# A change to a kernel

A Trainium2 kernel in raw Bass. Each change is traced through the code before it is run; then its result is given, and at the end why.

## The inputs

From the reference program:

~~~python
D_MODEL = 1024
BATCH = 1
SEQ = 512
DEPTH = 1
N_HEADS = 8
HEAD_DIM = 64
ATTN_WIDTH = N_HEADS * HEAD_DIM
KV_RANK = 128
IDX_HEADS = 8
IDX_DIM = 64
TOPK_MAX = 256
Q_BLOCK = 128
CHUNK = 128
GMLP_GROUPS = 4
GMLP_GROUP_DIM = 128
GMLP_WIDTH = GMLP_GROUPS * GMLP_GROUP_DIM
NUM_BUCKETS = 32
MAX_DISTANCE = 128
N_GROUPS = 4
EXPERTS_PER_GROUP = 8
N_EXPERTS = N_GROUPS * EXPERTS_PER_GROUP
TOP_K_INNER = 2
D_FF_EXPERT = 256
EPS = 1e-6
IN_SIZES = (ATTN_WIDTH, KV_RANK, IDX_HEADS * IDX_DIM, IDX_DIM, IDX_HEADS, GMLP_WIDTH, GMLP_WIDTH, D_MODEL, D_MODEL)
IN_COLS = ATTN_WIDTH + KV_RANK + IDX_HEADS * IDX_DIM + IDX_DIM + IDX_HEADS + 2 * GMLP_WIDTH + 2 * D_MODEL
DEPTH_2 = 2
N_HEADS_2 = 16
ATTN_WIDTH_2 = N_HEADS_2 * HEAD_DIM
DILATED_PATTERNS = ((128, 1), (512, 4), (2048, 16))
N_GROUPS_2 = len(DILATED_PATTERNS)
FOX_Q_BLOCK = 128
ROT_DIM = HEAD_DIM // 4
ROPE_THETA = 500000.0
D_FF = -(-8 * D_MODEL // (3 * 256)) * 256
RMS_EPS = 1e-6
NEG_INF = -1e30
def setup_inputs(seed=0):
    out = dict(first_inputs(seed))
    for name, value in second_inputs(seed + 1).items():
        if name != "x":
            out[name + "_2"] = value
    return out
def setup_inputs(seed=0):
    import zlib
    import numpy as np
    out = dict(_drawn_inputs(seed))
    spreads = {}
    factors = {'kv_norm_g': 4.367,
     'ln_v_g': 8.0,
     'ln_v_b': 5.228,
     'b_spatial': 8.0,
     'norm1_g': 3.17,
     'router_expert_b': 2.69,
     'final_norm_g': 4.301,
     'a_norm_2': 8.0,
     'b_norm_2': 6.675,
     'final_norm_2': 7.146,
     'ffn_norm_2': 5.805}
    for name, (base, spread) in spreads.items():
        noise = np.random.default_rng([zlib.crc32(name.encode()), seed]).standard_normal(out[name].shape)
        drawn = base * np.exp(spread * noise) if base else spread * noise
        out[name] = __import__('jax').numpy.asarray(drawn.astype(out[name].dtype))
    for name, factor in factors.items():
        out[name] = (out[name] * factor).astype(out[name].dtype)
    return out
~~~

## The kernel

This version passes the check below. Parts that the changes do not touch are left out, as marked.

~~~python
import concourse.bass as bass
from concourse import mybir
from contextlib import ExitStack
F32 = mybir.dt.float32
F32R = mybir.dt.float32r
I32 = mybir.dt.int32
ALU = mybir.AluOpType
ACT = mybir.ActivationFunctionType
AXX = mybir.AxisListType.X
P = 128
T = 512
NT = T // P
# ... lines 13 to 33 left out
C_IDENT = 0
# ... lines 35 to 60 left out
def two_blocks_kernel(nc, a):
# ... lines 62 to 76 left out
    r12 = small("r12", [P, 2, NT])
# ... lines 78 to 174 left out
    both = at("both", AR + 26.75, [P, NT, NE], F32R)
# ... lines 176 to 186 left out
    w_first = at("w_first", AR + 32, [P, 3, 2048])
    w_ring = [at("w_ring0", AR, [P, 3, 2048]), at("w_ring1", AR + 56, [P, 3, 2048])]
    up_high = at("up_high", 45, [P, 2, KD, 2 * FE], F32R)
    up_low = at("up_low", 77, [P, 2, KD, 2 * FE], F32R)
    xg = at("xg", 29, [R, 2, D])
    xt = at("xt", AR + 24, [P, 2, KD, 2 * R], F32R)
    lower = at("lower", AR + 81, [R, 2 * FE])
    gated = at("gated", AR + 83, [R, 2 * FE])
    sg = at("sg", AR + 85, [R, FE])
    he = at("he", AR + 86, [R, FE])
    het = at("het", AR + 87, [P, 2, R])
    y_out = at("y_out", AR + 88, [R, 2, D])
    y_in = at("y_in", AR, [P, 2, NT, D])
    gw1 = at("gw1", AR + 32, [P, D])
    gw2 = at("gw2", AR + 64, [P, D])
    qk = at("qk", AR, [P, 8, HALF])
    dqT = at("dqT", AR + 16, [P, 4, T])
    dkT = at("dkT", AR + 24, [P, 4, T])
    o_st = at("o_st", AR + 32, [P, NT, HALF])
    dV = at("dV", AR + 64, [P, 2, NT, HALF])
    rot = at("rot", AR + 40, [P, 4, 4, 8, 8])
    dsc = at("dsc", AR + 48, [P, 3, T])
    dPT = at("dPT", AR + 54, [P, 3, T])
    og_b = [at("og_b0", AR + 44, [P, 2, HALF]), at("og_b1", AR + 60, [P, 2, HALF])]
    act_high = at("act_high", AR, [P, 8, T], F32R)
    act_low = at("act_low", AR + 16, [P, 8, T], F32R)
    silu = at("silu", AR + 32, [P, 2, T])
    gu = at("gu", AR + 36, [P, 2, T])
    fqT = [at("fqT0", AR, [P, 2, T]), at("fqT1", AR + 12, [P, 2, T])]
    fkT = [at("fkT0", AR + 4, [P, 2, T]), at("fkT1", AR + 16, [P, 2, T])]
    fV = [at("fV0", AR + 8, [P, NT, QUAD * DH]), at("fV1", AR + 20, [P, NT, QUAD * DH])]
    ncb = [at("ncb0", AR + 24, [P, QUAD, T]), at("ncb1", AR + 32, [P, QUAD, T])]
    o_high = at("o_high", AR + 40, [P, KD, T], F32R)
    o_low = at("o_low", AR + 56, [P, KD, T], F32R)
    fo_tok = at("fo_tok", AR + 72, [P, NT, QUAD * DH])
    fsc = at("fsc", AR + 76, [P, 3, T])
    fPT = at("fPT", AR + 82, [P, 2, T])
    fw_raw = at("fw_raw", AR + 40, [P, KD, 16])
    fw_split = at("fw_split", AR + 40.5, [P, KD, 32], F32R)
    fb = at("fb", AR + 41.5, [P, 16])
    lgT = at("lgT", AR + 86, [32, T])
    fz = at("fz", AR + 93.75, [P, NT, 16])
    fm = at("fm", AR + 94, [P, NT, 16])
    fe = at("fe", AR + 94.25, [P, NT, 16])
    cT = at("cT", AR + 94.75, [16, T])
    d_band = nc.dram_tensor("d_band", [HH, P * BAND], F32, kind="Internal").ap()
    d_rows = nc.dram_tensor("d_rows", [2 * T, D], F32, kind="Internal").ap()
# ... lines 234 to 240 stand in the diff
    TB = bank[4:6]
    SB = bank[6:8]
    S3 = [bank[6], bank[7], bank[2]]
    T3 = [bank[4], bank[5], bank[3]]
    ident = cst[:, C_IDENT:C_IDENT + P]
    ones = cst[:, C_ONES:C_ONES + P]
    def sem(name):
        return ctx.enter_context(nc.semaphore(name))
    tile0_loaded = sem("tile0_loaded")
    tile1_loaded = sem("tile1_loaded")
    tile2_loaded = sem("tile2_loaded")
    tile3_loaded = sem("tile3_loaded")
    ident_loaded = sem("ident_loaded")
    q_high = sem("q_high")
    q_low = sem("q_low")
    cst_loaded = sem("cst_loaded")
    vec_loaded = sem("vec_loaded")
    gcol_loaded = sem("gcol_loaded")
    band_vec_loaded = sem("band_vec_loaded")
    raw0 = sem("raw0")
    raw1 = sem("raw1")
    high_done = sem("high_done")
    low_done = sem("low_done")
    block_used = sem("block_used")
    phase_done = sem("phase_done")
    dve_step = sem("dve_step")
    act_step = sem("act_step")
    nm_squares = sem("nm_squares")
    eps_made = sem("eps_made")
    nm_root = sem("nm_root")
    nm_rows = sem("nm_rows")
    turned = sem("turned")
    turn_high = sem("turn_high")
    turn_free = sem("turn_free")
    relb_wide_done = sem("relb_wide_done")
    band_psum = sem("band_psum")
    band_copied = sem("band_copied")
    band_stored = sem("band_stored")
    toep_loaded = sem("toep_loaded")
    in_out = sem("in_out")
    misc_copied = sem("misc_copied")
    in_evac = sem("in_evac")
    ln_loaded = sem("ln_loaded")
    ck_mean = sem("ck_mean")
    ck_root = sem("ck_root")
    uk_loaded = sem("uk_loaded")
    ix_scores = sem("ix_scores")
# ... lines 288 to 307 left out
    at_copied = sem("at_copied")
    at_out = sem("at_out")
    at_done = sem("at_done")
    x_again = sem("x_again")
    pj_out = sem("pj_out")
    pj_free = sem("pj_free")
    pj_sum = sem("pj_sum")
    pj_high = sem("pj_high")
    pj_low = sem("pj_low")
    wo_out = sem("wo_out")
    wo_free = sem("wo_free")
    rows_stored = sem("rows_stored")
    gains_loaded = sem("gains_loaded")
    rt_loaded = sem("rt_loaded")
    rt_g_made = sem("rt_g_made")
    rt_out = sem("rt_out")
    rt_exp_in = sem("rt_exp_in")
    rt_exp = sem("rt_exp")
    rt_ready = sem("rt_ready")
    rt_counted = sem("rt_counted")
    m_part = sem("m_part")
    rt_slots = sem("rt_slots")
    m_first = sem("m_first")
    m_high = sem("m_high")
    m_low = sem("m_low")
    m_xt_high = sem("m_xt_high")
    m_lower = sem("m_lower")
    m_gated = sem("m_gated")
    rt_tables = sem("rt_tables")
    m_up00 = sem("m_up00")
    m_up01 = sem("m_up01")
    m_up10 = sem("m_up10")
    m_up11 = sem("m_up11")
    m_dn0 = sem("m_dn0")
    m_dn1 = sem("m_dn1")
    m_gath0 = sem("m_gath0")
    m_gath1 = sem("m_gath1")
    m_scat0 = sem("m_scat0")
    m_scat1 = sem("m_scat1")
    m_turned = sem("m_turned")
    m_xt = sem("m_xt")
    m_het = sem("m_het")
    m_gu = sem("m_gu")
    m_silu = sem("m_silu")
    m_he = sem("m_he")
    m_he_turned = sem("m_he_turned")
    m_down = sem("m_down")
    m_y = sem("m_y")
# ... lines 356 to 361 stand in the diff
    dl_rot = sem("dl_rot")
    dl_stored0 = sem("dl_stored0")
    dl_stored1 = sem("dl_stored1")
    dl_ms_stored = sem("dl_ms_stored")
    mg_ms_loaded = sem("mg_ms_loaded")
    mg_a_loaded = sem("mg_a_loaded")
    mg_b_loaded = sem("mg_b_loaded")
    mg_exp_in = sem("mg_exp_in")
    mg_exp = sem("mg_exp")
    mg_scaled = sem("mg_scaled")
    mg_done = sem("mg_done")
    ao_high = sem("ao_high")
    ao_out = sem("ao_out")
    ao_free = sem("ao_free")
    ff_out = sem("ff_out")
    ff_silu = sem("ff_silu")
    ff_mul = sem("ff_mul")
    ff_high = sem("ff_high")
    ff_low = sem("ff_low")
    ff_down_out = sem("ff_down_out")
    ff_down_free = sem("ff_down_free")
    fo_loaded = sem("fo_loaded")
    fo_high = sem("fo_high")
    fo_lowd = sem("fo_lowd")
    fo_logit = sem("fo_logit")
    fo_e_in = sem("fo_e_in")
    fo_l = sem("fo_l")
    qi_high = sem("qi_high")
    fo_f = sem("fo_f")
    fo_c = sem("fo_c")
    fo_row = sem("fo_row")
    fo_ncb0 = sem("fo_ncb0")
    fo_ncb1 = sem("fo_ncb1")
    masks_made = sem("masks_made")
    ix_masked = sem("ix_masked")
    fo_out = sem("fo_out")
    fo_evac = sem("fo_evac")
    bo_out = sem("bo_out")
    bo_free = sem("bo_free")
    out_stored = sem("out_stored")
    raw_loaded = [raw0, raw1]
    tile_loaded = [tile0_loaded, tile1_loaded, tile2_loaded, tile3_loaded]
    fo_ncb = [fo_ncb0, fo_ncb1]
    m_up = [[m_up00, m_up01], [m_up10, m_up11]]
    m_dn = [m_dn0, m_dn1]
    block = ctx.enter_context(nc.Block())
    def shaped(t, slot, k):
        return t[:, slot, :].rearrange("p (k n) -> p k n", k=k)
# ... lines 410 to 441 left out
    AO_FILL += [("last", 0, 0), ("tile", 1), ("last", 1, 0), ("last", 0, 1), ("tile", 2), ("last", 1, 1),
                ("last", 0, 2), ("tile", 3), ("last", 1, 2), ("last", 0, 3), ("last", 1, 3)]
# ... lines 444 to 463 left out
    def _(sp):
# ... lines 465 to 494 left out
        sp.wait_ge(nm_rows, NT)
# ... lines 496 to 555 left out
        for t in range(NT):
            sp.wait_ge(nm_rows, NT + t + 1)
# ... lines 558 to 576 left out
        sp.wait_ge(rt_tables, 1)
        n_less = sp.value_load(trips[0:1, 1:2], min_val=NE // 2 - 1, max_val=TRIPS - 1)
        n_less2 = sp.value_load(trips[0:1, 2:3], min_val=NE // 2 - 2, max_val=TRIPS - 2)
        next_up(3, 1)
        next_up(4, 0)
        sp.wait_ge(m_down, 1)
        sp.dma_start(gw1[:, :], a["final_norm_g"].partition_broadcast(P)).then_inc(gains_loaded, 16)
        with sp.Fori(2, n_less) as i:
            next_down(2 * i - 1, 1)
            next_up(2 * i + 1, 1)
            next_down(2 * i, 0)
            next_up(2 * i + 2, 0)
        next_down(2 * n_less2 + 1, 1)
        next_up(2 * n_less2 + 3, 1)
        next_down(2 * n_less2 + 2, 0)
        next_down(2 * n_less2 + 3, 1)
        sp.wait_ge(xg_free, 1)
        load_wide(B_DIL + 1, a["a_w_in_2"][0], 4, 3 * D * GROUP_ORDER[0])
        sp.wait_ge(phase_done, 3 * 6)
        for piece, cols in enumerate(Y_COLS):
            for k in range(2):
                landed = tile_loaded[k if piece == 0 else piece + 1]
                sp.dma_start(y_in[:, k, :, cols], d_y[k * T:(k + 1) * T, cols].rearrange("(t p) n -> p t n", p=P))\
                  .then_inc(landed, 16)
        def dil_block(v, kind, kh):
            load_wide(B_DIL + (v * 3 + kind) * 2 + kh, a["a_w_in_2"][0], 4 * kh,
                      3 * D * group_of(v) + kind * D + HALF * (v // 3))
        def stored_rows(hf, i):
            sp.wait_ge(dl_stored0, 32 * (2 * hf + i + 1))
            sp.wait_ge(dl_stored1, 32 * (2 * hf + i + 1))
            sp.wait_ge(x_again, 32)
            if hf:
                sp.wait_ge(mg_done, NT)
            for t in range(NT):
                dst = xn[:, t, HALF:D] if i == 0 else og_b[t // 2][:, t % 2, :]
                sp.dma_start(dst, d_o[i, t * P:(t + 1) * P, HALF * hf:HALF * hf + HALF])\
                  .then_inc(mg_a_loaded if i == 0 else mg_b_loaded, 16)
        def stored_sums(hf):
            sp.wait_ge(dl_ms_stored, 64 * (hf + 1))
            if hf:
                sp.wait_ge(mg_done, NT)
            for i in range(2):
                for kind in range(2):
                    sp.dma_start(msm[:, kind, 1 + i, :].rearrange("p (t h) -> p t h", h=HH),
                                 d_ms[hf, i, kind].rearrange("(t p) h -> p t h", p=P)).then_inc(mg_ms_loaded, 16)
        for v in range(6):
            for kind in range(3):
# ... lines 624 to 635 stand in the diff
                    if v % 3 == 2 and kind == 1 and kh == 0:
                        stored_rows(v // 3, 0)
                    if v == 3 and kind == 1 and kh == 0:
                        stored_sums(0)
                        stored_rows(0, 1)
        for half in range(2):
            load_wide(B_AOUT + half, a["a_w_out_2"][0], 0, 512 * half)
        load_wide(B_AOUT + 2, a["a_w_out_2"][0], 4, 0)
        stored_sums(1)
        stored_rows(1, 1)
        load_wide(B_AOUT + 3, a["a_w_out_2"][0], 4, 512)
        w_b = a["b_w_in_2"][0]
        def ffn_loads(l):
            w_gu, w_dn = by_k(a["ffn_w_gu_2"][l]), a["ffn_w_down_2"][l]
            for r, chunks in enumerate(FF_ROUNDS):
                n0 = B_FFN[l] + FF_BLOCK[r]
                with sp.Fori(0, chunks // 2) as i:
                    for c in range(2):
                        slot = (n0 + c) % 2
                        dst = shaped(raw, slot, 8)
                        col = P * (FF_CHUNK[r] + c) + 2 * P * i
                        load(n0 + c + 2 * i, slot, [(dst[:, :, 0:P], w_gu[:, :, bass.ds(col, P)]),
                                                    (dst[:, :, P:2 * P], w_gu[:, :, bass.ds(col + FF, P)])])
                if l == 0 and r == 0:
                    sp.wait_ge(dl_rot, 12)
                    sp.dma_start(fw_raw[:, :, :], by_k(w_b)[:, :, 3 * D:3 * D + 16]).then_inc(fo_loaded, 16)
                    sp.dma_start(fb[:, :], a["b_f_2"][0].partition_broadcast(P)).then_inc(fo_loaded, 16)
                for half in range(2):
                    for i in range(2):
                        n = n0 + chunks + 2 * half + i
                        k0, kn = ffn_part(r, half, i)
                        k0 += FF_CHUNK[r]
                        dst = shaped(raw, n % 2, 4)
                        src = by_k(w_dn)
                        load(n, n % 2, [(dst[:, k:k + kn // 2, :],
                                         src[:, k0 + k:k0 + k + kn // 2, 512 * half:512 * half + 512])
                                        for k in (0, kn // 2)])
        ffn_loads(0)
        def fox_load(r, kind):
            load_tall(B_FOX + 3 * r + kind, w_b, kind * D + 256 * r)
        def decay_rows(r):
            sp.dma_start(ncb[r % 2][:, :, :], d_c[QUAD * r:QUAD * r + QUAD, :].partition_broadcast(P))\
              .then_inc(fo_ncb[r % 2], 16)
        fox_load(0, 0)
        fox_load(0, 1)
        fox_load(0, 2)
# ... lines 682 to 688 stand in the diff
            if r > 1:
                fox_load(r, 0)
                sp.wait_ge(at_max, 96 + 16 * (r - 1))
                decay_rows(r)
            fox_load(r, 1)
            fox_load(r, 2)
        for kh in range(2):
            for half in range(2):
                load_wide(B_BOUT + 2 * kh + half, a["b_w_out_2"][0], 4 * kh, 512 * half)
        ffn_loads(1)
        sp.dma_start(gw2[:, :], a["final_norm_2"].partition_broadcast(P)).then_inc(gains_loaded, 16)
        for t in range(NT):
            sp.wait_ge(nm_rows, 7 * NT + t + 1)
            sp.dma_start(a["out"][0, t * P:(t + 1) * P, :], xn[:, t, :]).then_inc(out_stored, 16)
        sp.wait_ge(out_stored, 16 * NT)
    @block.tensor
    def _(pe):
        def phase_mark():
            pe.drain().then_inc(phase_done, 1)
        def phase_end(k):
            phase_mark()
            pe.wait_ge(phase_done, 3 * k)
        def pass3(out, sta, mov, start, stop):
            pe.matmul(out, sta[0], mov[0], start=start, stop=False)
            pe.matmul(out, sta[0], mov[1], start=False, stop=False)
            return pe.matmul(out, sta[1], mov[0], start=False, stop=stop)
        def narrow(out, split, mov, n, k):
            def high_part():
                return pe.matmul(out, split[:, k, :], mov[0], start=(k == 0), stop=(k == KD - 1))
            def low_part():
                return pe.matmul(out[0:n, :], split[:, k, 0:n], mov[1], start=False, stop=False)
            if k == 0:
                high_part()
                return low_part()
            low_part()
            return high_part()
        def weights(slot, k):
            return shaped(w_high, slot, k), shaped(w_low, slot, k)
        def block_ready(n):
            pe.wait_ge(low_done, n + 1)
        def keep_clock(n, place=SB[1], cols=512):
            for _ in range(n):
                pe.matmul(place[:, 0:cols], ident, cst[:, 0:cols], start=True, stop=True)
        chunk = [0]
        def turn(tiles):
            m = chunk[0]
            chunk[0] += 1
            if m >= 2:
                pe.wait_ge(turn_free, m - 1)
            for t, src in enumerate(tiles):
                last = pe.transpose(TB[m % 2][:, t * P:(t + 1) * P], src, ident)
            last.then_inc(turned, 1)
        def first_turns(rows, ready, clock=True):
# ... lines 742 to 744 left out
            for tiles in (range(NT - 1), range(NT - 1, NT)):
                ready(tiles[-1] + 1)
                for c in range(2):
                    for t in tiles:
                        last = pe.transpose(TB[(chunk[0] + c) % 2][:, t * P:(t + 1) * P],
                                            rows[:, t, c * P:(c + 1) * P], ident)
# ... lines 751 to 755 left out
        def turn_norm(r, product):
            first = chunk[0]
            first_turns(xn, lambda n: pe.wait_ge(nm_rows, NT * r + n), r > 0)
# ... lines 759 to 783 left out
        def tall(n, j0, before=None):
# ... lines 785 to 812 left out
        def bias_row(h):
# ... lines 814 to 817 left out
            pe.matmul(SB[0][:, 0:T], relb_wide[:, h, :], onehot_r[:, 0:T], start=True, stop=True)
            pe.matmul(SB[1][:, 0:P], relb_wide[:, h, :], onehot_r[:, T:BAND], start=True, stop=True)\
# ... lines 820 to 828 left out
        for kh in range(2):
            by_rows(B_V + kh, 4, hh, 4 * kh, 4, G, lambda t: in_free(12 + t), in_out, kh == 0, kh == 1)
# ... lines 831 to 833 left out
        def index_scores(unit):
# ... lines 835 to 838 left out
            out, cols, k = SB[unit % 2], slice(qt * P, (qt + 1) * P), (qt + 1) * P
# ... lines 840 to 884 left out
        for t in range(NT):
            pe.matmul((SB + TB)[t][:, :], ckvT[:, t * P:(t + 1) * P], w_uv[:, :], start=True, stop=True)\
              .then_inc(kv_out, 1)
        def attend(base, tile0, q_, k_, v_, sc_, pt_, mask, steps, each, heads=HH, turns=0):
# ... lines 889 to 901 left out
            def turn_probs(u):
# ... lines 903 to 905 left out
                for kt in range(u // heads + 1):
                    last = pe.transpose(T3[u % deep][:, kt * P:(kt + 1) * P],
                                        sc_[:, u % 3, kt * P:(kt + 1) * P], ident)
# ... lines 909 to 984 left out
        for half in range(2):
            for kh in range(2):
                if half == 0:
                    pe.wait_ge(pj_low, 4 * kh + 4)
# ... lines 989 to 993 left out
                by_rows(B_WOUT + 2 * half + kh, 4, (merged_high[kh], merged_low[kh]), 0, 4, G, wait_free, wo_out,
                        kh == 0, kh == 1)
# ... lines 996 to 1012 left out
        keep_clock(4, TB[0])
        pe.wait_ge(rt_ready, 1)
        for q in range(NT):
            last = pe.matmul(SB[1][0:NE, 0:8], both[:, q, :], ones_r[:, 0:8], start=(q == 0), stop=(q == NT - 1))
        last.then_inc(rt_counted, 1)
        for t in range(NT):
            for q in range(t + 1):
                last = pe.matmul(SB[0][:, t * NE:(t + 1) * NE], ones_r[:, :] if q < t else tris_r[:, :],
# ... lines 1021 to 1026 left out
        keep_clock(2, TB[0])
        pe.wait_ge(rt_ready, 3)
        for c in range(2 * NT):
            last = pe.matmul(SB[0][0:R, 0:SLOTS], row_hot[:, c, :], slot_hot[:, c, :], start=(c == 0), stop=(c == 2 * NT - 1))
        last.then_inc(rt_counted, 1)
        keep_clock(4, TB[0])
# ... lines 1033 to 1037 left out
        def turn_rows(j, b):
            for k in range(KD):
                last = pe.transpose(TB[b][:, k * R:(k + 1) * R], xg[:, b, k * P:(k + 1) * P], ident[0:R, 0:R])
            last.then_inc(m_turned, 1)
        def turn_he():
            for c in range(2):
                last = pe.transpose(SB[0][:, c * R:(c + 1) * R], he[:, c * P:(c + 1) * P], ident[0:R, 0:R])
# ... lines 1045 to 1094 left out
        pe.matmul(SB[1][0:R, 0:R], ident[:, 0:R], ident[:, 0:R], start=True, stop=True)
# ... lines 1096 to 1103 left out
        def project(v, i, between=None):
            kind, q = divmod(i, 4)
            pair, kh = slot_parts(v, q)
            n = B_DIL + (v * 3 + kind) * 2 + kh
# ... lines 1108 to 1110 left out
            for t in (2 * pair, 2 * pair + 1):
                m = 12 * v + 4 * kind + t
                if kh == 0 and v:
                    pe.wait_ge(dl_evac, m - 1)
                elif kh == 0 and kind and m >= 6:
                    pe.wait_ge(dl_evac, m - 5)
                for k in range(4):
                    sta = [tokens(x, 4 * kh + k, t, order_of(v)) for x in hh]
                    last = pass3(bank_of(v, kind, t)[:, :], sta, (wh[:, k, :], wl[:, k, :]),
                                 kh + k == 0, kh == 1 and k == 3)
                if kh == 1:
# ... lines 1122 to 1142 left out
                    turn_some(half)
                project(v, i, middle)
                turn_some(whole)
        def first_four(c):
            if c % 4 == 0:
                block_ready(B_DIL + c // 4)
            wh, wl = weights((B_DIL + c // 4) % 2, 4)
            for t in range(NT):
                last = pass3(bank_of(0, 0, t)[:, :], [tokens(x, c, t, order_of(0)) for x in hh],
                             (wh[:, c % 4, :], wl[:, c % 4, :]), c == 0, c == KD - 1)
                if c == KD - 1:
                    last.then_inc(dl_out, 1)
            if c == 3:
                last.then_inc(block_used, 1)
        ao_steps = [(f, k) for f, n in enumerate(AO_LENGTH) for k in range(n)]
        last_turns = ao_steps.index((AO_FILL.index(("tile", NT - 1)), 0))
        ao_steps.insert(last_turns + 2, ao_steps.pop(last_turns))
        def out_step(f, k):
            what, out = AO_FILL[f], G[2 + f % 2]
            if k == 0 and f >= 2:
                pe.wait_ge(ao_free, f - 1)
            if what[0] == "chunk":
                pe.wait_ge(mg_done, NT)
                c = what[1]
                for t in range(NT):
                    last = pe.transpose(out[:, t * P:(t + 1) * P], xn[:, t, c * P:(c + 1) * P], ident)
            elif what[0] == "tile":
                t = what[1]
                pe.wait_ge(mg_done, NT + t + 1)
                for c in range(4):
                    last = pe.transpose(out[:, c * P:(c + 1) * P], xn[:, t, HALF + c * P:HALF + (c + 1) * P], ident)
            else:
                half, t = what[1:]
                k0 = 0 if what[0] == "first" else 4
                if k == 0:
                    pe.wait_ge(ao_free, 4 if k0 == 0 else AO_FILL.index(("tile", t)) + 1)
                    block_ready(B_AOUT + k0 // 2 + half)
                wh, wl = weights((B_AOUT + k0 // 2 + half) % 2, 4)
                last = pass3(out[:, :], [tokens(x, k0 + k, t, 0) for x in hh], (wh[:, k, :], wl[:, k, :]),
                             k == 0, k == 3)
            if k == AO_LENGTH[f] - 1:
                last.then_inc(ao_out, 1)
        first = chunk[0]
        first_turns(X, lambda n: pe.wait_ge(y_summed, n))
        for c in range(2, KD + 2):
            pe.wait_ge(turn_free, first + c - 1)
            first_four(c - 2)
            if c in (2, 4):
# ... lines 1191 to 1196 stand in the diff
        unit0 = 32
        for v in range(6):
            g = group_of(v)
            hu = 2 if g == 0 else 4
            per_tile = HH // hu
            units = NT * per_tile
            def scores(u):
                if u >= 2:
                    pe.wait_ge(at_read, unit0 - 32 + u)
                for i in range(4):
                    for w in (u, u + 1):
                        t, q = divmod(w, per_tile)
                        keys = ([t, t - 1] if t else [0, 0]) if g == 0 else [t]
                        e, z = divmod(i, len(keys))
                        h = first_head(q, hu) + 2 * e
                        rows = slice(DH * (h % 2), DH * (h % 2) + DH)
                        last = pe.matmul(SB[w % 2][:, i * P:(i + 1) * P], dqT[rows, h // 2, t * P:(t + 1) * P],
                                         dkT[rows, h // 2, keys[z] * P:(keys[z] + 1) * P], start=True, stop=True)
                        if i == 3:
                            last.then_inc(at_scores, 1)
            def turn_probs(u):
                pe.wait_ge(at_prob, unit0 + u + 1)
                if u >= 2:
                    pe.wait_ge(at_copied, unit0 + u - 1)
                for c in range(4):
                    last = pe.transpose(TB[u % 2][:, c * P:(c + 1) * P], dsc[:, u % 3, c * P:(c + 1) * P], ident)
                last.then_inc(at_turned, 1)
            def times_values(u):
                t, q = divmod(u, per_tile)
                pe.wait_ge(at_copied, unit0 + u + 1)
                if q == 0:
                    pe.wait_ge(at_done, NT * (v + 1) + t - 1)
                for e in range(hu):
                    h = first_head(q, hu) + 2 * e
                    keys = ([t, t - 1] if t else [0, 0]) if g == 0 else [t]
                    for z, kt in enumerate(keys):
                        o = (e * len(keys) + z) * P
                        last = pe.matmul(G[t % 2][:, h * DH:(h + 1) * DH], dPT[:, u % 3, o:o + P],
                                         dV[:, v % 2, kt, h * DH:(h + 1) * DH], start=(z == 0), stop=(z == len(keys) - 1))
                if q == per_tile - 1:
                    last.then_inc(at_out, 1)
            def pair(u):
                turn_probs(u)
                turn_probs(u + 1)
                if u + 2 < units:
                    scores(u + 2)
                if u >= 1:
                    times_values(u - 1)
# ... lines 1245 to 1354 left out
        for k in range(KD):
            last = narrow(SB[0][0:32, :], fw_split, [x[:, k, :] for x in hh], 16, k)
# ... lines 1357 to 1388 left out
        for k in range(KD):
            if k == 3:
                pe.wait_ge(fo_high, 2)
                for t in range(NT):
                    last = pe.transpose(SB[1][:, t * 32:(t + 1) * 32], lgT[:, t * P:(t + 1) * P], ident[0:32, 0:32])
# ... lines 1394 to 1396 left out
        for t in range(NT):
            for q in range(t + 1):
                last = pe.matmul(SB[1][0:16, t * P:(t + 1) * P], fz[:, q, :], ones if q < t else cst[:, C_TRI:C_TRI + P],
# ... lines 1400 to 1433 left out
    def _(act):
# ... lines 1435 to 1455 left out
        def second_squares(t):
            act.wait_ge(nm_rows, 2 * NT + t + 1)
# ... lines 1458 to 1464 left out
        def turned_high(dst, scale=None):
# ... lines 1466 to 1469 left out
            act.activation(dst, TB[m % 2][:, :], ACT.Copy, **kw).then_inc(turn_high, 1)
# ... lines 1471 to 1522 left out
        for i in range(4):
            for unit in range(6 * i, 6 * i + 6):
# ... lines 1525 to 1528 left out
                act.activation(sc[:, unit % 2, 0:k], SB[unit % 2][:, 0:k], ACT.Relu).then_inc(ix_relu, 1)
# ... lines 1530 to 1549 left out
        for t in range(NT):
            act.wait_ge(kv_out, 5 + t)
            act.activation(V[:, t, :], (SB + TB)[t][:, :], ACT.Copy).then_inc(kv_copied, 1)
# ... lines 1553 to 1628 left out
        def router_rows(t):
            for g in range(2):
                act.wait_ge(turned, chunk[0] + 1)
                act.activation(x_turn[:, 4 * g:4 * g + 4, t * P:(t + 1) * P],
                               TB[chunk[0] % 2][:, :].rearrange("p (k n) -> p k n", k=4), ACT.Copy)\
# ... lines 1634 to 1643 left out
        def turned_he(j):
            act.wait_ge(m_he_turned, j + 1)
            act.activation(het[:, :, :], SB[0][:, 0:2 * R].rearrange("p (c n) -> p c n", c=2), ACT.Copy)\
# ... lines 1647 to 1655 left out
        def rows_high(j, b):
# ... lines 1657 to 1659 left out
            act.activation(xt[:, b, :, 0:R], TB[b][:, :].rearrange("p (k n) -> p k n", k=KD), ACT.Copy)\
# ... lines 1661 to 1689 left out
        period(2 * n_less2 + 2, 0, n_less2 + 2)
        gate(2 * n_less2 + 2, 0)
        turned_he(2 * n_less2 + 2)
        gate(2 * n_less2 + 3, 1)
        split_high(B_DIL, B_DIL % 2, B_DIL // 2 + 1)
        turned_he(2 * n_less2 + 3)
        root_table()
        phase_mark()
        split_high(B_DIL + 1, (B_DIL + 1) % 2, (B_DIL + 1) // 2 + 1)
        first_after = {2: (0, 1), 3: (2,), 4: (3,)}
        second_after = {4: (0,), 5: (1, 2), 7: (3,)}
        for c in range(KD):
            turned_high(h_high[:, c, :], gg[:, c:c + 1])
            for t in first_after.get(c, ()):
                norm_tile(2 * NT + t, t, y_summed, 2 * NT + t + 1)
            for t in second_after.get(c, ()):
                second_squares(t)
            if c == 6:
                half_read()
                ahead(B_DIL)
        phase_mark()
        phase_mark()
        def empty_pair(v, i):
            kind, q = divmod(i, 4)
            pair, kh = slot_parts(v, q)
            for t in (2 * pair, 2 * pair + 1) if kh else ():
                m = 12 * v + 4 * kind + t
                act.wait_ge(dl_out, m + 1)
                dst = dV[:, v % 2, t, :] if kind == 2 else qk[:, 4 * kind + t, :]
                act.activation(dst, bank_of(v, kind, t)[:, :], ACT.Copy, scale=r12[:, order_of(v), t:t + 1])\
                   .then_inc(dl_evac, 1)
        def next_block(v, i):
            kind, q = divmod(i, 4)
            pair, kh = slot_parts(v, q)
            if pair == 1:
                if kh == 0:
                    half_read()
                ahead(B_DIL + (3 * v + kind) * 2 + kh)
        ao_groups = groups_after(AO_STEPS, AO_ENDS)
        def after_group(f):
            what = AO_FILL[f]
            if what[0] == "chunk":
                act.wait_ge(ao_out, f + 1)
                act.activation(h_high[:, what[1], :], G[2 + f % 2][:, :], ACT.Copy).then_inc(ao_high, 1)
            elif what[0] == "tile":
                act.wait_ge(ao_out, f + 1)
                act.activation(h_high[:, 4:8, what[1] * P:what[1] * P + P],
                               G[2 + f % 2][:, :].rearrange("p (k n) -> p k n", k=4), ACT.Copy).then_inc(ao_high, 1)
# ... lines 1738 to 1744 stand in the diff
        unit0 = 32
        for v in range(6):
            g = group_of(v)
            chunk[0] += 8
            hu = 2 if g == 0 else 4
            w = T // hu
            per_tile = HH // hu
            units = NT * per_tile
            def copy(u):
                act.wait_ge(at_turned, unit0 + u + 1)
                act.activation(dPT[:, u % 3, :], TB[u % 2][:, :], ACT.Copy).then_inc(at_copied, 1)
            sums = msm[:, 1, 0, :] if g == 0 else dms[:, g - 1, 1, :]
            def merge_weights(t):
                act.wait_ge(mg_exp_in, NT * (v // 3) + t + 1)
                act.activation(mw[:, :, :], mw[:, :, :], ACT.Exp).then_inc(mg_exp, 1)
            def unit(u):
                act.wait_ge(at_max, unit0 + u + 1)
                for e in range(hu):
                    col = HH * (u // per_tile) + first_head(u % per_tile, hu) + 2 * e
                    last = act.activation(dsc[:, u % 3, e * w:(e + 1) * w], dsc[:, u % 3, e * w:(e + 1) * w],
                                          ACT.Exp, bias=nmx[:, col:col + 1], accum_out=sums[:, col:col + 1])
                last.then_inc(at_prob, 1)
                if g == 0 and u and u % per_tile == 0:
                    merge_weights(u // per_tile - 1)
                if g == 0 and u == units - 1:
                    merge_weights(NT - 1)
            u = 0
            if v < 5:
                for i in range(9):
                    n = units_after(v)[i]
                    for e in range(n):
                        unit(u + e)
                        if e == 0 and u:
                            copy(u - 1)
                    empty_pair(v + 1, i)
                    if n == 2:
                        copy(u)
                    next_block(v + 1, i)
                    u += n
            for u in range(u, units):
                unit(u)
                if u:
                    copy(u - 1)
                if v == 5:
                    if u == 1:
                        empty_pair(v, 11)
                    if u == 2:
                        next_block(v, 11)
# ... lines 1793 to 1806 left out
            norm_tile(NT * 4 + t, t, ao_free, AO_FILL.index(("last", 1, t)) + 1)
# ... lines 1808 to 1865 left out
        act.activation(lgT[:, :], SB[0][0:32, :], ACT.Copy).then_inc(fo_high, 1)
# ... lines 1867 to 1894 left out
    def _(dve):
# ... lines 1896 to 1913 left out
        def turned_low(dst, high, scale=None):
# ... lines 1915 to 1918 left out
            if scale is None:
                last = sub(dst, TB[m % 2][:, :], high.bitcast(F32))
            else:
                last = dve.scalar_tensor_tensor(out=dst, in0=TB[m % 2][:, :], scalar=scale,
                                                in1=high.bitcast(F32), op0=ALU.mult, op1=ALU.subtract)
            last.then_inc(turn_free, 1)
        def turned_chunk():
# ... lines 1926 to 1928 left out
            return TB[m % 2]
        def norm_tile(q, t, dst, wide=None, turned=False):
# ... lines 1931 to 1943 left out
            last.then_inc(nm_rows, 1)
# ... lines 1945 to 1951 left out
        def bias_row(h):
            dve.wait_ge(band_psum, h + 1)
            dve.tensor_scalar(band[:, h, 0:T], SB[0][:, :], -1.0, None, ALU.mult).then_inc(band_copied, 1)
            dve.tensor_scalar(band[:, h, T:BAND], SB[1][:, 0:P], -1.0, None, ALU.mult).then_inc(band_copied, 1)
# ... lines 1956 to 1962 left out
        dve.tensor_copy(ident_r[:, :], ident)
# ... lines 1964 to 2183 left out
        step(dve.scalar_tensor_tensor(out=more[:, :], in0=SB[1][0:NE, 0:steps_of], scalar=1.0 / R,
# ... lines 2185 to 2199 left out
        step(mul(r2[:, :, :].rearrange("p (k t) e -> p k (t e)", k=2),
                 pick[:, :, :, :].rearrange("p k t e -> p k (t e)"),
                 SB[0][:, 0:NT * NE].unsqueeze(1).broadcast_to([P, 2, NT * NE])))
# ... lines 2203 to 2231 left out
        dve.tensor_scalar(slot_rows[:, :], SB[0][0:R, 0:SLOTS], float(OOB), None, ALU.add).then_inc(rt_slots, 1)
# ... lines 2233 to 2245 left out
        def rows(j, b):
            dve.wait_ge(m_xt_high, j + 1)
            sub(xt[:, b, :, R:2 * R], TB[b][:, :].rearrange("p (k n) -> p k n", k=KD),
# ... lines 2249 to 2323 left out
        def first_rows(t):
            dve.wait_ge(nm_root, 2 * NT + t + 1)
            step(dve.reciprocal(rstd[:, t:t + 1], rms[:, t:t + 1]))
            dve.scalar_tensor_tensor(out=xn[:, t, :], in0=X[:, t, :], scalar=rstd[:, t:t + 1], in1=gw1[:, :],
                                     op0=ALU.mult, op1=ALU.mult).then_inc(nm_rows, 1)
# ... lines 2329 to 2349 left out
        dil_low(4)
        first_rows(1)
        first_rows(2)
        dil_low(5)
        first_rows(3)
        dil_low(6)
        dil_low(7)
        dve.wait_ge(nm_root, 4 * NT)
        step(dve.reciprocal(rstd2[:, :], rms[:, :]))
        mul(r12[:, 0, :], rstd[:, :], rstd2[:, :]).then_inc(nm_rows, NT)
        phase_mark()
        phase_mark()
        stored = [dl_stored0, dl_stored1]
        def rotate(v, kind):
            order = order_of(v)
            dve.wait_ge(dl_evac, 12 * v + 4 * (kind + 1))
            qv = qk[:, 4 * kind:4 * kind + 4, :].rearrange("p a (h d) -> p a h d", h=HH)
            x1, x2 = qv[:, :, :, 0:8], qv[:, :, :, 8:16]
            cos = cst[:, C_COS + 64 * order:C_COS + 64 * order + 32].rearrange("p (a f) -> p a f", f=8)\
                .unsqueeze(2).broadcast_to([P, 4, 8, 8])
            sin = cst[:, C_SIN + 64 * order:C_SIN + 64 * order + 32].rearrange("p (a f) -> p a f", f=8)\
                .unsqueeze(2).broadcast_to([P, 4, 8, 8])
            mul(rot[:, 0], x1, cos)
            mul(rot[:, 1], x2, sin)
            mul(rot[:, 2], x2, cos)
            step(mul(rot[:, 3], x1, sin))
            sub(x1, rot[:, 0], rot[:, 1])
            add(x2, rot[:, 2], rot[:, 3]).then_inc(dl_rot, 1)
            dve.wait_ge(dl_rot, 2 * v + kind + 1)
        ao_groups = groups_after(AO_STEPS, AO_ENDS)
        def after_group(f):
            what, g_ = AO_FILL[f], G[2 + f % 2]
            if what[0] == "chunk":
                dve.wait_ge(ao_high, what[1] + 1)
                sub(h_low[:, what[1], :], g_[:, :], h_high[:, what[1], :].bitcast(F32)).then_inc(ao_free, 1)
            elif what[0] == "tile":
                dve.wait_ge(ao_high, 4 + what[1] + 1)
                part = (slice(0, P), slice(4, 8), slice(what[1] * P, what[1] * P + P))
                sub(h_low[part], g_[:, :].rearrange("p (k n) -> p k n", k=4), h_high[part].bitcast(F32))\
                   .then_inc(ao_free, 1)
            else:
                dve.wait_ge(ao_out, f + 1)
                half, t = what[1:]
                if what[0] == "last":
                    dve.wait_ge(ao_free, AO_FILL.index(("first", half, t)) + 1)
                x = X[:, t, 512 * half:512 * half + 512]
                add(x, g_[:, :], x).then_inc(ao_free, 1)
        def copy_turned():
# ... lines 2398 to 2403 stand in the diff
        dve.wait_ge(x_again, 32)
        unit0 = 32
        for v in range(6):
            g = group_of(v)
            hu = 2 if g == 0 else 4
            w = T // hu
            per_tile = HH // hu
            units = NT * per_tile
            hf = v // 3
            most = msm[:, 0, 0, :] if g == 0 else dms[:, g - 1, 0, :]
            def heads_of(x):
                return x.rearrange("p (h d) -> p h d", h=HH)
            def merge_in(t):
                c = slice(HH * t, HH * t + HH)
                if t == 0:
                    dve.wait_ge(mg_ms_loaded, 64 * (hf + 1))
                    step(dve.tensor_tensor(out=m12[:, :], in0=msm[:, 0, 1, :], in1=msm[:, 0, 2, :], op=ALU.max))
                step(dve.tensor_tensor(out=top[:, :], in0=m12[:, c], in1=msm[:, 0, 0, c], op=ALU.max))
                sub(mw[:, :, :], msm[:, 0, :, c], top[:, :].unsqueeze(1).broadcast_to([P, 3, HH])).then_inc(mg_exp_in, 1)
            def merge_scale(t):
                c = slice(HH * t, HH * t + HH)
                dve.wait_ge(mg_exp, NT * hf + t + 1)
                dve.wait_ge(at_prob, unit0 + per_tile * (t + 1))
                step(mul(ms_w[:, :, :], mw[:, :, :], msm[:, 1, :, c]))
                step(dve.tensor_reduce(out=mtot[:, :], in_=ms_w[:, :, :].rearrange("p g h -> p h g"), axis=AXX,
                                       op=ALU.add))
                step(dve.reciprocal(mtot[:, :], mtot[:, :]))
                step(mul(mw[:, :, :], mw[:, :, :], mtot[:, :].unsqueeze(1).broadcast_to([P, 3, HH])))
                if t == 0:
                    dve.wait_ge(mg_a_loaded, 64 * (hf + 1))
                    dve.wait_ge(mg_b_loaded, 64 * (hf + 1))
                a_, b_ = xn[:, t, HALF:D], og_b[t // 2][:, t % 2, :]
                mul(heads_of(a_), heads_of(a_), mw[:, 1, :].unsqueeze(2).broadcast_to([P, HH, DH]))
                mul(heads_of(b_), heads_of(b_), mw[:, 2, :].unsqueeze(2).broadcast_to([P, HH, DH])).then_inc(mg_scaled, 1)
                dve.wait_ge(mg_scaled, 2 * (NT * hf + t) + 1)
                add(a_, a_, b_).then_inc(mg_scaled, 1)
            def tile_end(t):
                if g == 0:
                    if t < NT - 1 or v < 5:
                        merge_scale(t)
                    a_, b_ = xn[:, t, HALF:D], og_b[t // 2][:, t % 2, :]
                    dve.wait_ge(mg_scaled, 2 * (NT * hf + t) + 2)
                    dve.wait_ge(at_out, NT * (v + 1) + t + 1)
                    mul(heads_of(b_), heads_of(G[t % 2][:, :]),
                        mw[:, 0, :].unsqueeze(2).broadcast_to([P, HH, DH])).then_inc(at_done, 1)
                    dve.wait_ge(at_done, NT * (v + 1) + t + 1)
                    add(xn[:, t, HALF * hf:HALF * hf + HALF], a_, b_).then_inc(mg_done, 1)
                else:
# ... lines 2452 to 2455 left out
            for u in range(units):
# ... lines 2457 to 2465 left out
                dve.scalar_tensor_tensor(out=view, in0=SB[u % 2][:, :].rearrange("p (e w) -> p e w", e=hu),
# ... lines 2467 to 2537 left out
        z = SB[1][:, 0:128].rearrange("p (t h) -> p t h", h=32)
# ... lines 2539 to 2546 left out
        dve.tensor_copy(cT[:, :], SB[1][0:16, :]).then_inc(fo_row, 1)
# ... lines 2548 to 2580 left out
    def _(pool):
# ... lines 2582 to 2594 left out
        def column(i):
            dst, v = vecs[i]
            return pool.dma_start(dst, v.rearrange("(k p) -> p k", p=P), allow_slow_non_contiguous=True)
# ... lines 2598 to 2734 left out
def kernel(**inputs):
# ... lines 2736 to 2740 left out
    for name, value in [(n, inputs[n]) for n in _INPUTS] + list(_tables().items()):
        value = np.ascontiguousarray(value)
        arrays["in_" + name] = value
        a[name] = nc.dram_tensor("in_" + name, value.shape, mybir.dt.from_np(value.dtype),
                                          kind="ExternalInput").ap()
    a["out"] = nc.dram_tensor("out", (1, T, D), F32, kind="ExternalOutput").ap()
# ... lines 2747 to 2749 left out
~~~

## The check

Each version is built for the chip and then run in the instruction-level simulator with its race detector on. The run must end, and the outputs must be finite and agree with the reference within bounds. A version can fail by a data race, a semaphore race, a deadlock, NaN or inf, wrong values, a read of memory that it has not written, or a refusal by the build. The simulator fills memory that was never written with NaN and refuses most reads of bytes that still belong to an earlier tile.

## Change 1, to the kernel above

~~~diff
--- before.py
+++ after.py
@@ -234,7 +234,6 @@
     d_y = nc.dram_tensor("d_y", [2 * T, D], F32, kind="Internal").ap()
     d_o = nc.dram_tensor("d_o", [2, T, D], F32, kind="Internal").ap()
     d_c = nc.dram_tensor("d_c", [16, T], F32, kind="Internal").ap()
-    d_r = nc.dram_tensor("d_r", [T], F32, kind="Internal").ap()
     d_ms = nc.dram_tensor("d_ms", [2, 2, 2, T, HH], F32, kind="Internal").ap()
     bank = [ctx.enter_context(nc.psum_tensor(f"bank{i}", [P, 512], F32)) for i in range(8)]
     G = bank[0:4]
@@ -356,6 +355,8 @@
     m_idx = sem("m_idx")
     y_summed = sem("y_summed")
     xg_free = sem("xg_free")
+    r_turned = sem("r_turned")
+    r_moved = sem("r_moved")
     row_moved = sem("row_moved")
     dl_out = sem("dl_out")
     dl_evac = sem("dl_evac")
@@ -624,12 +625,6 @@
                 for kh in range(2):
                     if v or kind:
                         dil_block(v, kind, kh)
-                    if v == 0 and kind == 1 and kh == 0:
-                        sp.wait_ge(nm_rows, 4 * NT)
-                        sp.dma_start(d_r.rearrange("(t p) -> p t", p=P), r12[:, 0, :],
-                                     allow_slow_non_contiguous=True).then_inc(row_moved, 16)
-                        sp.wait_ge(row_moved, 16)
-                        sp.dma_start(r12[:, 1, :], d_r.rearrange("(p t) -> p t", t=NT)).then_inc(row_moved, 16)
                     if v == 0 and kind == 2 and kh == 0:
                         sp.wait_ge(dl_out, NT)
                         sp.dma_start(X[:, :, :], xn[:, :, :]).then_inc(x_again, 16)
@@ -682,7 +677,7 @@
         fox_load(1, 0)
         sp.wait_ge(fo_row, 1)
         sp.dma_start(d_c, cT[:, :]).then_inc(row_moved, 16)
-        sp.wait_ge(row_moved, 48)
+        sp.wait_ge(row_moved, 16)
         decay_rows(0)
         decay_rows(1)
         for r in range(1, 4):
@@ -1191,6 +1186,10 @@
                 pe.wait_ge(y_summed, 2 * NT if c == 2 else 3 * NT)
             if c < KD:
                 turn([X[:, t, c * P:(c + 1) * P] for t in range(NT)])
+        pe.wait_ge(nm_rows, 4 * NT)
+        for i in range(NT):
+            last = pe.matmul(SB[1][0:P // NT, NT * i:NT * i + NT], ident[:, i:P:NT], r12[:, 0, :], start=True, stop=True)
+        last.then_inc(r_turned, 1)
         for i in range(4, 8):
             project(0, i)
         project_values(0, 8)
@@ -1738,7 +1737,7 @@
             elif what[2] == NT - 1:
                 act.wait_ge(ao_out, f + 1)
                 ahead(B_AOUT + (0 if what[0] == "first" else 2) + what[1])
-        act.wait_ge(row_moved, 32)
+        act.wait_ge(r_moved, NT)
         for i in range(2, 12):
             empty_pair(0, i)
             next_block(0, i)
@@ -2398,6 +2397,9 @@
             for kind, m in QK_TURNS:
                 src = turned_chunk()
                 dve.tensor_copy([dqT, dkT][kind][:, m, :], src[:, :]).then_inc(turn_free, 1)
+        dve.wait_ge(r_turned, 1)
+        for t in range(NT):
+            dve.tensor_copy(r12[P // NT * t:P // NT * (t + 1), 1, :], SB[1][0:P // NT, t:NT * NT:NT]).then_inc(r_moved, 1)
         rotate(0, 0)
         rotate(0, 1)
         copy_turned()
~~~

### Trace

1. The diff, hunk by hunk.
 - DRAM tensor `d_r` goes.
 - Semaphores `r_turned` and `r_moved` are new.
 - SP loses its `nm_rows` wait, two DMAs through `d_r` and one `row_moved` wait.
 - SP's later `row_moved` wait drops from 48 to 16.
 - PE gains a wait on `nm_rows` 16 and four matmuls into `SB[1]` (bank 7), partitions 0-31, columns 0-15, then `r_turned`.
 - ACT waits `r_moved` 4 in place of `row_moved` 32.
 - DVE waits `r_turned` 1, then makes four copies from `SB[1]` into `r12[:, 1, :]`.

2. Is the permutation the same? The old path stored token 128t+p from `r12[p, 0, t]` and loaded token 4p'+t' into `r12[p', 1, t']`. Setting p = 4j+i gives p' = 32t+j and t' = i. The new stationary `ident[:, i:P:NT]` has 32 columns, column j selecting row 4j+i, so `SB[1][j, 4i+t]` = `r12[4j+i, 0, t]`. The copy for t reads columns t, t+4, t+8, t+12 into partitions 32t to 32t+31. For t=0 those are columns 0,4,8,12; for t=2: 2,6,10,14 into partitions 64-95; for t=3: 3,7,11,15 into 96-127. Element i is column 4i+t, so the values match.

3. Are the operands legal? `ident` and `r12` are both F32, and the contraction has 128 rows on both sides. The output is 32 partitions by 4 columns in one bank. Each matmul has `start=True`. The Trainium skill's PSUM page says that this clears written bits, not data, so the columns of i=0 survive i=1,2,3. DVE takes one PSUM input and writes fp32 to SBUF; input and output start in quadrants 0 and t. The skill's Vector page treats an output quadrant change as a held start, not a hang, and there are no two SBUF inputs. All 128 partitions of slot 1 are written. Nothing illegal appears.

4. Counts of `nm_rows`: two earlier norms give 8, `first_rows` 0..3 give 12, and the `mul(r12[:, 0, :], ...)` adds `NT`, giving 16. PE's `wait_ge(nm_rows, 4 * NT)` is met by that `mul`, so slot 0 is written before it is read. DVE reaches the `mul` after `dil_low(7)`, which needs from PE only work that PE has already issued. ACT's `second_squares` come before its wait on `r_moved`. No cycle arises there.

5. Does the new chain close? PE increments `r_turned` before `project(0, 4)`; DVE waits for 1, makes four increments, and ACT waits for 4. ACT then evacuates and raises `dl_evac`, on which `rotate` and later projections wait. `r_moved` has one incrementing engine and a full-count wait. That closes it.

6. Did the removed SP wait protect something else? The next printed SP step is `sp.wait_ge(dl_out, NT)` followed by the DMA `X <- xn`, formerly behind `nm_rows` 16. The fourth `dl_out` increment comes after c == 7, which waits `turn_free` for the last chunk. That increment comes from `dil_low(7)`, which DVE issues after `first_rows(3)`. VectorE is a strict FIFO, so all xn rows are written and X has been read. PE's turns of X are earlier on PE too. The DMA stays ordered.

7. `row_moved` now has a single printed incrementer, the `d_c` DMA with 16. `wait_ge(row_moved, 16)` therefore means it has landed. `d_r` has no printed user left.

8. Who uses bank 7 next? After the four matmuls PE goes directly to `project(0, 4)`. Here kind=1, q=0. `slot_parts` and `bank_of` are left out, but much is fixed by printed lines. ACT starts at `empty_pair(0, 2)` and has already done `ahead(B_DIL)` for kh=0, so for v=0 q runs (pair 0, kh 0), (pair 1, kh 0), (pair 0, kh 1), (pair 1, kh 1). Hence `project(0, 4)` handles m = 4 and m = 5 with kh=0.

9. Which waits stand ahead of those writes? `if kh == 0 and v` is false at v=0. `elif kh == 0 and kind and m >= 6` is false for m = 4 and 5. For m=6 the wait is `dl_evac` 1, for m=7 it is 2, for m=11 it is 6. That is a rotation over six banks: unit m reuses the bank of m-6. Units 0-3 fill four, and units 4 and 5 take two fresh ones without a wait.

10. Which six? `TB` carries turns through `turn` and `turned_chunk` during `project_values(0, 8)`, whose units m = 10 and 11 fall on the same two banks as m = 4 and 5. The turns wait on `turn_free`, not on `dl_evac`, so `TB` cannot serve both. Units 0-3 also coexist with turns in `TB`. The remaining banks are `G` (0-3) and `SB` (6-7), exactly six. So `SB[1]` belongs to the rotation, as m = 5 if the order is G then SB.

11. Could `SB[1]` instead hold one of units 0-3? Then the four new matmuls would overwrite a product that ACT has not evacuated, since ACT is held at `r_moved`. Either order touches the bank. With G first, the only question is whether DVE's read is finished before unit 5 writes.

12. Does PE learn that DVE's four copies are done? No printed PE line waits on `r_moved`. `block_ready(B_DIL + 2)` waits `low_done`. DVE's printed stream after `r_turned` is the copies, `rotate(0, 0)`, `rotate(0, 1)`, `copy_turned()`; no weight split stands between the copies and `rotate`, and `rotate(0, 0)` needs `dl_evac` 4. The low split of that block is then either earlier on DVE or on another engine, and its high split, ACT's `ahead(B_DIL)`, stands before ACT's wait on `r_moved`, so it orders nothing after the copies. Lines 1108-1110 are left out; their visible role is block readiness and weights.

13. `dl_evac` 1, waited for at m=6, would imply `r_moved` 4, but unit 5 is written in the same pair loop as unit 4, before m=6. Unit 4 puts 4 × 3 = 12 matmuls into its own bank, then unit 5 starts on bank 7. DVE's four reads run in that time, ordered after PE only by `r_turned`; nothing orders them before unit 5. The skill's PSUM page says that TensorE writing and VectorE reading one bank and quadrant together is a collision, disjoint columns included, and that guarding is by bank. Time between them is not an order.

14. Forecast: permutation, counts, SP ordering and legality close. The remaining fault is the unordered DVE read of `SB[1]` against PE's write of unit 5 in `project(0, 4)`, a write-after-read that a race detector should report before any output is compared. The reservation is that `bank_of` is left out and was inferred from the six-bank wait.

Verdict before the run: it fails with a data race (chance of passing: 27 in 100).

### Result

The version failed with a data race.

~~~text
PsumBankConflict: PSUM bank conflict (core 0): DVE READ(bank7) and the earlier PE WRITE(bank7) both use PSUM bank 7, partitions 0-31, and nothing orders them: the earlier instruction is PE instruction #2971 and engine DVE is only synchronized with PE instructions through #2953.
Prior Instruction I-3502 :  PE Matmult out=[dt.float32@bank7_set:[[512, 128], [1, 512]]] in=[dt.float32r@w_high_88_set+2560:[[4096, 128], [1, 512]], dt.float32r@h_low_91_set+513:[[4096, 128], [4, 128]]] start_tensor_calc=False stop_tensor_calc=False tile_size=(128, 128) tile_position=(0, 0) 
Current Instruction I-14560 : DVE TensorCopy wait:S[r_turned]>=1 out=[dt.float32@r12_53_set+4:[[8, 32], [1, 4]]] in=[dt.float32@bank7_set:[[512, 32], [4, 4]]]  update:S[r_moved]++1
~~~

## Trying a fix

Steps 13 and 14 found it. PE's `last.then_inc(r_turned, 1)` matches #2953; 12 matmuls of unit 4 and six of unit 5 make #2971, writing `bank7` beside DVE's `r_moved` copy. PE needs `r_moved` at `NT` before `project(0, 4)`, whose shared body then stays untouched.

~~~diff
--- before.py
+++ after.py
@@ -1191,4 +1191,5 @@
             last = pe.matmul(SB[1][0:P // NT, NT * i:NT * i + NT], ident[:, i:P:NT], r12[:, 0, :], start=True, stop=True)
         last.then_inc(r_turned, 1)
+        pe.wait_ge(r_moved, NT)
         for i in range(4, 8):
             project(0, i)
~~~

All four DVE copies must finish before PE can write bank 7 again, and `NT` is exactly their increment count. The copies need only `r_turned`, which PE raises before its new wait, so no cycle shows in the printed lines. The remaining risk is a hidden ordering that the removed SP wait supplied, or a left-out DVE step that needs later PE work. Both look small, because the run already reached the first copy. Chance of passing: 90 in 100.

The patched version passed the check.

The pass confirms that holding PE until all four copies are done removes the unordered pair, and that the new wait closes no cycle; the patched version was not run on a chip. The patch cures the fault and keeps the on-chip permutation. It gives up the overlap of the copies with unit 4, whose 12 matmuls write another bank; a wait between units 4 and 5 would keep it, but that variant was not run.

## Why change 1 failed

The rule comes from the message and from the Trainium skill's PSUM page: two engines that use one bank and quadrant need an order between them. Before the change none was needed here, because the permutation went through `d_r` by DMA and left `SB[1]` alone between the turns of X and unit 5. A chip would be exposed too. Overlap raises `PSUM_COLLISION` and mostly gives wrong reads, and a late DVE would read projection sums into `r12`. How often either happens was not measured.

The trace in hindsight. The forecast was right, with this cause. Steps 9, 12 and 13 decided it, and they hold: no `dl_evac` wait for m = 4 and 5, no PE wait on `r_moved`, and 12 matmuls before bank 7.

Steps 8 to 11 inferred the unprinted `slot_parts` from ACT's printed lines and `bank_of` from the wait `m - 5`. The distance 2971 − 2953 = 18 = 12 + 6 bears out unit 5 on bank 7, and so speaks against step 11's alternative of one of units 0-3. The checker named the pair from the other side, as a DVE read after an earlier PE write, but it is the same unordered pair. Step 6 is wrong in one detail: after the removed lines SP first runs `dil_block` for kind 1, kh 1 and for kind 2, kh 0, and only then reaches `sp.wait_ge(dl_out, NT)`. Its argument for the order of the DMA does not use that detail. The trace named no second fault, and the patched version passed with its permutation and counts unchanged.

To carry over. When a change borrows a PSUM bank for a small product read by another engine, find the next use of that bank and quadrant by any engine other than the reader, and the wait before it that covers the read. The last use before the borrowed product needs the same look. The first units of a bank rotation may carry no wait at all.
